# A change to a kernel

A Trainium2 kernel in raw Bass. Each change is traced through the code before it is run; then its result is given, and at the end why.

## The inputs

From the reference program:

~~~python
D_MODEL = 1024
BATCH = 1
SEQ = 1024
DEPTH = 2
DEC_BATCH = 8
DEC_SEQ = 1
PAST_LEN = 2048
PAGE_SIZE = 128
A_HEADS = 4
A_DK = 128
A_DV = 128
HGRN_CHUNK = 64
B_HEADS = 8
B_KV_HEADS = 2
B_GROUP = B_HEADS // B_KV_HEADS
B_HD = 64
L_CMP = 32
D_CMP = 16
CMP_HID = 64
L_SLC = 64
N_SEL = 16
WINDOW = 512
Q_BLOCK = 128
SEL_FORCE = 1e9
CONV_DIM = D_MODEL
CONV_W = 3
D_FF = 2816
EPS = 1e-6
N_A = (DEPTH + 1) // 2
N_C = DEPTH // 2
AB_MIX = A_HEADS * A_DV + B_HEADS * B_HD
KV_W = 2 * B_KV_HEADS * B_HD
AB_SPLIT = (A_HEADS * A_DK, A_HEADS * A_DK, A_HEADS * A_DV, A_HEADS * A_DV,
            B_HEADS * B_HD, KV_W, KV_W, KV_W, 3 * B_HEADS)
AB_IN = sum(AB_SPLIT)
kernel_name = 'hgrn2_nsa_shortconv_convffn_step'
_drawn_inputs = setup_inputs
def setup_inputs(seed: int = 0) -> dict:
    key = jax.random.key(seed)
    ks = iter(jax.random.split(key, 32))
    def nrm(shape, scale):
        return jax.random.normal(next(ks), shape, jnp.float32) * scale
    def gain(shape):
        return 1.0 + nrm(shape, 0.05)
    n_pages = PAST_LEN // PAGE_SIZE
    n_used = DEC_BATCH * n_pages
    n_pool = (5 * n_used + 3) // 4
    wb = min(WINDOW, PAST_LEN)
    page_table = jax.random.permutation(next(ks), n_pool)[:n_used].reshape(DEC_BATCH, n_pages).astype(jnp.int32)
    return {
        'x_prompt': nrm((BATCH, SEQ, D_MODEL), 1.0),
        'x_sample': nrm((DEC_BATCH, DEC_SEQ, D_MODEL), 1.0),
        'cache_cmp_kv': nrm((n_pool, PAGE_SIZE, N_A, 2, B_KV_HEADS, B_HD), 1.0),
        'cache_slc_kv': nrm((n_pool, PAGE_SIZE, N_A, 2, B_KV_HEADS, B_HD), 1.0),
        'state_win_kv': nrm((N_A, DEC_BATCH, wb, 2, B_KV_HEADS, B_HD), 1.0),
        'state_hgrn': nrm((N_A, DEC_BATCH, A_HEADS, A_DK, A_DV), 0.5),
        'state_sconv': nrm((N_C, DEC_BATCH, CONV_W - 1, CONV_DIM), 1.0),
        'state_ffn': nrm((DEPTH, DEC_BATCH, CONV_W - 1, 2 * D_FF), 1.0),
        'page_table': page_table,
        'norm_mix': gain((DEPTH, D_MODEL)),
        'norm_ffn': gain((DEPTH, D_MODEL)),
        'norm_final': gain((D_MODEL,)),
        'ab_w_in': nrm((N_A, D_MODEL, AB_IN), D_MODEL ** -0.5),
        'ab_w_out': nrm((N_A, AB_MIX, D_MODEL), AB_MIX ** -0.5),
        'hgrn_lb_logits': nrm((N_A + 1, A_HEADS * A_DK), 0.5),
        'hgrn_norm': gain((N_A, A_HEADS * A_DV)),
        'cmp_pe': nrm((N_A, 2, L_CMP, B_HD), 0.5),
        'cmp_w1': nrm((N_A, 2, L_CMP * B_HD, CMP_HID), (L_CMP * B_HD) ** -0.5),
        'cmp_w2': nrm((N_A, 2, CMP_HID, B_HD), CMP_HID ** -0.5),
        'c_w_in': nrm((N_C, D_MODEL, 3 * CONV_DIM), D_MODEL ** -0.5),
        'c_conv': nrm((N_C, CONV_W, CONV_DIM), CONV_W ** -0.5),
        'c_w_out': nrm((N_C, CONV_DIM, D_MODEL), CONV_DIM ** -0.5),
        'ffn_up': nrm((DEPTH, D_MODEL, 2 * D_FF), D_MODEL ** -0.5),
        'ffn_conv': nrm((DEPTH, CONV_W, 2 * D_FF), CONV_W ** -0.5),
        'ffn_down': nrm((DEPTH, D_FF, D_MODEL), D_FF ** -0.5),
    }
def setup_inputs(seed=0):
    import zlib
    import numpy as np
    out = dict(_drawn_inputs(seed))
    spreads = {}
    factors = {}
    for name, (base, spread) in spreads.items():
        noise = np.random.default_rng([zlib.crc32(name.encode()), seed]).standard_normal(out[name].shape)
        drawn = base * np.exp(spread * noise) if base else spread * noise
        out[name] = __import__('jax').numpy.asarray(drawn.astype(out[name].dtype))
    for name, factor in factors.items():
        out[name] = (out[name] * factor).astype(out[name].dtype)
    return out
~~~

## The kernel

This version passes the check below. Parts that the changes do not touch are left out, as marked.

~~~python
from contextlib import ExitStack, contextmanager
import numpy as np
# ... lines 3 to 8 stand in the diff
AX_X = mybir.AxisListType.X
ds = bass.ds
P = 128
D = 1024
KD = D // P
T = 1024
NB = 8
TT = T + NB
NC = T // P
TN = 3
TW = TT // TN
FF = 2816
KF = FF // P
KH = KF // 2
HA = 4
LEV = 7
HB, HD = 8, 64
# ... lines 26 to 34 left out
NSEL = 16
EPS = 1e-6
# ... lines 37 to 42 stand in the diff
    def up(self, instruction):
        instruction.then_inc(self.sem, 1)
        self.k += 1
    def settle(self):
        self.engine.wait_ge(self.sem, self.base + self.k)
    def link(self, instruction):
        self.up(instruction)
        self.settle()
    @contextmanager
    def turns(self, count, per):
        start = self.base + self.k
        with self.engine.Fori(0, count) as i:
            self.base, self.k = i * per + start, 0
            yield i
            assert self.k == per, f"the body raises {self.k} times, not {per}"
        self.base, self.k = start + count * per, 0
def at(i, per, first):
    return first if i is None else i * per + first
HEAD_TILES = 5
HEAD_PS = HEAD_TILES + 1 + 1 + NC + 1
PLAN = {}
PLAN_N = {}
def plan():
    u, w = 2, 0
    for name, tiles, chunks in (
        ("norm0", 1, 0), ("heads", HA * HEAD_PS, HA * HEAD_TILES), ("kv", 12, 6), ("gates", 1, 0),
        ("squeeze", 2 * (NB + 1), 0), ("sample", 8, 0),
        ("mix_out", KD, KD), ("norm1", 1, 0), ("up0", 2 * KF, 2 * KF), ("down0", KD, 2 * KD), ("norm2", 1, 0),
        ("conv_in", 3 * KD, 3 * KD), ("conv_out", KD, KD), ("norm3", 1, 0), ("up1", 2 * KF, 2 * KF), ("down1", KD, 2 * KD),
        ("norm4", 1, 0),
    ):
        PLAN[name] = (u, w)
        PLAN_N[name] = tiles
# ... lines 76 to 81 left out
def program(nc, x, wk8, wdn, small, cst, hmask, s_hgrn, wgate, pages, cmp_t, slc_kt, slc_v, win_kt, win_v, state_win,
            w1, w2, pe_t, csn, bias_w, bias_s, tri, table, table_c, s_ff, w_ff, s_sc, w_sc,
            o_y, o_hgrn_p, o_hgrn_s, o_cmp_p, o_slc_p, o_win_p, o_cmp_s, o_slc_s, o_win_s, o_sc, o_ff):
    with ExitStack() as ctx:
        def sb(name, shape, dt=F32):
            return ctx.enter_context(nc.sbuf_tensor(name, shape, dt))
        def sem(name):
            return ctx.enter_context(nc.semaphore(name))
        xT = sb("xT", [P, KD, TT])
        hT = sb("hT", [P, KD, TT])
        W = sb("W", [P, 2, WCH])
        R = sb("R", [P, 31900])
        sm = sb("sm", [P, NORMS * KD + 12])
        lb = sb("lb", [P, 5, HA])
        cs = sb("cs", [P, 4, P])
        eps = sb("eps", [P, 8])
# ... lines 98 to 100 left out
        def reg(at0, *shape):
            n = 1
            for s in shape:
                n *= s
            v = R[:, at0:at0 + n]
            if len(shape) == 2:
                v = v.rearrange("p (a b) -> p a b", b=shape[1])
            if len(shape) == 3:
                v = v.rearrange("p (a b c) -> p a b c", b=shape[1], c=shape[2])
            return v
        mix = reg(0, KD, TT)
# ... lines 112 to 123 left out
        S = reg(o + 15120, P)
# ... lines 125 to 151 left out
        SCO, RANK, SELB = (reg(30856 + n * NBLK, NBLK)[0:64] for n in range(3))
# ... lines 153 to 162 left out
        TAB, TABC = reg(15416, T + 640), reg(17080, NC, 64)
        SS = reg(17592, 3, 1792)
# ... lines 165 to 171 stand in the diff
        FS = reg(o, 2 * KF, 2, NB)
        FW = reg(o + 704, 2 * KF, 3)
        FO = reg(o + 836, 2 * KF, 2 * (NB + 1))
        CSS = reg(o + 1628, KD, 2, NB)
# ... lines 176 to 181 stand in the diff
        w_in = [sem(f"w_in{n}") for n in range(2)]
        ps_full = sem("ps_full")
        ps_free = [sem(f"ps_free{n}") for n in range(2)]
        sq_here = sem("sq_here")
        acc_here = sem("acc_here")
        h_here = sem("h_here")
# ... lines 188 to 207 left out
        half_used = sem("half_used")
# ... lines 209 to 241 left out
        pv_full = sem("pv_full")
        pv_free = sem("pv_free")
# ... lines 244 to 247 left out
        up_in = sem("up_in")
        y_here = sem("y_here")
        silu_here = sem("silu_here")
        z_here = sem("z_here")
        u_here = sem("u_here")
        st_here = sem("st_here")
        out_y = sem("out_y")
# ... lines 255 to 260 stand in the diff
        def wide(u):
            return bank(u)[:, :, 0:TW]
        def three(v):
            return v.rearrange("p (n m) -> p n m", n=TN)
        def wait_full(e, u, i=None, per=0):
            e.wait_ge(ps_full, at(i, per, u - 1))
        def wait_free(e, u, i=None, per=0):
            e.wait_ge(ps_free[u % 2], at(i, per // 2, u // 2))
        def wait_emptied(e, u, i=None, per=0):
            wait_free(e, u + 2, i, per)
        block = ctx.enter_context(nc.Block())
        U_N0, _ = PLAN["norm0"]
        U_H, W_H = PLAN["heads"]
        HP2, HT2 = 2 * HEAD_PS, 2 * HEAD_TILES
        U_KV, W_KV = PLAN["kv"]
# ... lines 276 to 281 stand in the diff
        groups = [-(-(i + 1 + min(i + 1, 5) + 1) // 4) for i in range(NC)]
        def blocks(i):
            wide_ones = ([("slc", t, (NC - 1 - i + t) * P) for t in range(i + 1)]
                         + [("win", t, T + (4 - i + t) * P) for t in range(max(0, i - 4), i + 1)])
            return wide_ones[:1] + [("cmp", 0, T + 640)] + wide_ones[1:]
        units = [(i, j, half) for i in range(NC) for j in range(HA) for half in range(2)]
        group_at = [0]
        for i, _, _ in units:
# ... lines 290 to 300 left out
        def pages_of(engine, first, what, dst, signal, free=lambda: None):
            with engine.Fori(0, NPG // 4) as j:
                pages = [engine.value_load(pg[0:1, ds(first + j * 4 + n, 1)], min_val=0, max_val=NPOOL - 1)
                         for n in range(4)]
                for n, page in enumerate(pages):
                    if n == 0:
                        free()
                    src = what[ds(page, 1)]
                    src = src.rearrange("a p b -> p a b" if len(what.shape) == 3 else "a p k b -> p (a k) b")
                    engine.dma_start(dst(j * 4 + n), src).then_inc(signal, 16)
# ... lines 311 to 317 left out
        def slc_pages(engine, b):
# ... lines 319 to 323 left out
            with engine.Fori(0, NB // 2 - 1) as i:
                pages_of(engine, i * (2 * NPG) + (b + 2) * NPG, slc_kt, key, kb_in[b],
                         lambda: engine.wait_ge(kb_used, at(i, 2, b + 1)))
            engine.wait_ge(rank_done, 1)
            pages_of(engine, b * NPG, slc_v, value, vb_in[b])
# ... lines 329 to 334 stand in the diff
                sp.dma_start(xT[:, k, :], x[:, k, :]).then_inc(x_in[k], 16)
            sp.dma_start(cs[:, :, :], cst).then_inc(c_in, 16)
            sp.dma_start(sm[:, :], small).then_inc(c_in, 16)
# ... lines 338 to 340 left out
            for w in range(2):
                sp.dma_start(W[:, w, 0:D], wk8[w]).then_inc(w_in[w], 16)
            with sp.Fori(0, HA // 2) as i:
                for hh in range(2):
                    for k in range(HEAD_TILES):
                        w = W_H + hh * HEAD_TILES + k
                        wait_full(sp, U_H + hh * HEAD_PS + k, i, HP2)
                        sp.dma_start(W[:, w % 2, 0:D].unsqueeze(1),
                                     wk8[ds(i * HT2 + (w + 2), 1)].rearrange("a p n -> p a n")
                                     ).then_inc(w_in[w % 2], 16)
            for n in range(6):
                wait_full(sp, kv_tile[n])
                sp.dma_start(W[:, n % 2, 0:D], wk8[W_KV + n + 2]).then_inc(w_in[n % 2], 16)
# ... lines 354 to 362 left out
            sp.wait_ge(mix_here, HA)
# ... lines 364 to 373 left out
            wait_full(sp, U_S + 7)
# ... lines 375 to 405 stand in the diff
            states(0)
# ... lines 407 to 433 stand in the diff
            sp.wait_ge(nat_out, 16 * 6)
# ... lines 435 to 439 left out
        def _(pool):
            pool.memset(eps[:, 0:1], EPS).then_inc(ps_free[0], 1)
            pool.memset(eps[:, 1:2], 0.0).then_inc(ps_free[1], 1)
            pool.memset(eps[:, 2:3], 0.0).then_inc(acc_here, 2)
            pool.memset(eps[:, 3:4], 0.0).then_inc(sn_out, 16)
# ... lines 445 to 450 stand in the diff
                    h = i * 2 + hh
                    pool.dma_start(SL, s_hgrn[:, ds(h, 1)].rearrange("b a k v -> k (b a) v")).then_inc(sl_in, 16)
                    pool.wait_ge(f_here, at(i, 2, hh + 1))
                    pool.tensor_tensor(KT, ones[:, 0:1].to_broadcast([P, TT]), FT, ALU.subtract).then_inc(k_here, 1)
                    pool.wait_ge(k_here, at(i, 2, hh + 1))
                    wait_emptied(pool, u + 1, i, HP2)
                    for lev in range(LEV):
# ... lines 458 to 462 left out
                        pool.tensor_tensor(g[:, :, 1, :], g[:, :, 1, :], q[:, :, 1, :], ALU.mult).then_inc(g_here, 1)
                    pool.wait_ge(s_here, at(i, 2 * (NC + 1), hh * (NC + 1) + 1))
                    pool.tensor_tensor(QE, QE, QT[:, 0:T], ALU.mult)
                    pool.wait_ge(exp_here, at(i, 2 * (LEV + 2), (hh + 1) * (LEV + 2)))
                    pool.tensor_tensor(KE, KE, KT[:, 0:T], ALU.mult).then_inc(g_here, 1)
                    pool.wait_ge(sn_here, at(i, 2, hh + 1))
            pool.dma_start(o_win_s[:, 0:WIN - 1], state_win[:, 1:WIN]).then_inc(win_copied, 16)
            pool.wait_ge(mix_here, HA)
# ... lines 471 to 478 left out
            for n, (i, _, _) in enumerate(units):
# ... lines 480 to 497 stand in the diff
                    pool.wait_ge(u_here, at(i, 2, 2 * KF + n + 1))
                    o18 = CO[:, ds(t, 1), :]
                    smp = o18[:, :, 2:2 + 2 * NB].rearrange("p a (b r) -> p a b r", r=2)
# ... lines 501 to 508 stand in the diff
            act.activation(lb[:, 1:3, :], lb[:, 1:3, :], ACT.Exp).then_inc(lb_exp, 1)
            for k in range(KD):
                act.wait_ge(x_in[k], 16)
                act.wait_ge(acc_here, k + 1)
                act.activation(SQ[k % 2], xT[:, k, :], ACT.Square).then_inc(sq_here, 1)
            wait_full(act, U_N0)
            act.activation(three(RS), wide(U_N0), ACT.Sqrt, bias=eps[:, 0:1]).then_inc(ps_free[U_N0 % 2], 1)
            with act.Fori(0, HA // 2) as i:
                for hh in range(2):
# ... lines 518 to 520 left out
                    act.activation(three(FT), wide(u), ACT.Sigmoid).then_inc(ps_free[u % 2], 1)
# ... lines 522 to 524 left out
                    act.activation(three(QT), wide(u + 1), ACT.Copy).then_inc(ps_free[(u + 1) % 2], 1)
                    act.wait_ge(a_here, at(i, 2 * NC, (hh + 1) * NC))
# ... lines 527 to 538 left out
                    act.activation(three(mix[:, ds(h + HA, 1), :].rearrange("p a n -> p (a n)")), wide(u + 4), ACT.Copy,
                                   scale=HD ** -0.5).then_inc(ps_free[u % 2], 1)
# ... lines 541 to 567 left out
            def turn(n):
                u = kv_turn[n]
                wait_full(act, u)
                act.activation(turned[n], bank(u)[:, 0:2, :].rearrange("p a b -> p (a b)"), ACT.Copy)
                act.activation(SNT[0:NB, n, :], bank(u)[0:NB, 2, 0:P], ACT.Copy).then_inc(ps_free[u % 2], 1)
                wait_emptied(act, u)
                rows = turned[n].rearrange("p (c d) -> p c d", d=P)
                if n >= 4:
                    rows = rows[:, NC - WIN // P:]
                act.dma_start(kv_out[n].rearrange("(c p) d -> p c d", p=P), rows).then_inc(nat_out, 16)
                act.dma_start(kv_out_s[n], SNT[0:NB, n, :]).then_inc(snat_out, 16)
# ... lines 579 to 604 left out
            for n, (row, c) in enumerate(((PC[:, 0:NCS], 0), (SW, 2), (SX, 1))):
                act.wait_ge(sx_max, n + 1)
                act.activation(row, row, ACT.Exp, bias=NM[:, c:c + 1], accum_out=DS[:, c:c + 1]).then_inc(sx_exp, 1)
            def first(n, i, j, half):
# ... lines 609 to 613 left out
            def heads_out(pair):
                i, j = pair // HA, pair % HA
                act.wait_ge(pv_full, 2 * pair + 2)
                act.activation(mix[:, HA + j, i * P:(i + 1) * P], PS[:, 6 + pair % 2, 0:P], ACT.Copy).then_inc(pv_free, 1)
            def second(n, i, j, half):
                for g in range(groups[i]):
                    m = len(blocks(i)[4 * g:4 * g + 4])
                    act.wait_ge(t_full, group_at[n] + g + 1)
                    act.activation(PT[:, half, 4 * g * P:(4 * g + m) * P], PS[:, 4 + (group_at[n] + g) % 2, 0:m * P], ACT.Copy
                                   ).then_inc(t_free, 1)
                if half == 0 and n:
                    heads_out(n // 2 - 1)
# ... lines 626 to 670 stand in the diff
            dve.memset(ACC, 0.0).then_inc(dve_done, 1)
            own.k += 1
            dve.wait_ge(c_in, 16 * 5)
            lg = sm[:, NORMS * KD:NORMS * KD + 8].rearrange("p (a h) -> p a h", a=2)
            own.link(dve.tensor_tensor(lb[:, 0, :], lg[:, 0, :], lg[:, 1, :], ALU.max))
            dve.tensor_tensor(lb[:, 1, :], lg[:, 0, :], lb[:, 0, :], ALU.subtract)
            dve.tensor_tensor(lb[:, 2, :], lg[:, 1, :], lb[:, 0, :], ALU.subtract).then_inc(lb_sum, 1)
# ... lines 678 to 682 left out
            for k in range(KD):
                dve.wait_ge(sq_here, k + 1)
                dve.wait_ge(acc_here, k + 2)
                dve.tensor_tensor(ACC, ACC, SQ[k % 2], ALU.add).then_inc(acc_here, 1)
# ... lines 687 to 799 left out
            other, mine = SCO.unsqueeze(1).to_broadcast(square), SCO.unsqueeze(2).to_broadcast(square)
# ... lines 801 to 843 left out
            def first(n, i, j, half):
# ... lines 845 to 856 left out
            def second(n, i, j, half):
                rg = RG[:, n % 3, :]
                dve.wait_ge(ex_here, n + 1)
                dve.reciprocal(rg, DG[:, n % 3, :]).then_inc(rd_here, 1)
# ... lines 861 to 863 left out
                if i == 0:
                    dve.scalar_tensor_tensor(rg[:, 0:1], rg[:, 0:1], VALID, gate[:, 0:1], ALU.mult, ALU.mult)
                    dve.tensor_tensor(rg[:, 1:3], rg[:, 1:3], gate[:, 1:3], ALU.mult).then_inc(rg_here, 1)
                else:
                    dve.tensor_tensor(rg, rg, gate, ALU.mult).then_inc(rg_here, 1)
# ... lines 869 to 873 left out
            attention(1, first, second)
            dve.wait_ge(pv_full, len(units))
            dve.wait_ge(nat_out, 16 * 6)
            dve.wait_ge(snat_out, 16 * 6)
# ... lines 878 to 900 stand in the diff
                own.up(dve.scalar_tensor_tensor(y[:, 0:T], row[:, 0:T], weight(0), y[:, 0:T], ALU.mult, ALU.add))
                ins = dve.scalar_tensor_tensor(y[:, T:TT], old(0), weight(0), y[:, T:TT], ALU.mult, ALU.add)
                if last is None:
                    own.link(ins)
# ... lines 905 to 950 stand in the diff
                pe.wait_ge(c_in, 16 * 5)
                pe.wait_ge(acc_here, 2 + KD * (n + 1))
                wait_free(pe, u)
                for m in range(TN):
                    ins = pe.matmul(wide(u)[:, m, :], mean_d, ACC[:, m * TW:(m + 1) * TW], start=True, stop=True)
                ins.then_inc(ps_full, 1)
            def tile(u, w, src, i=None, up=0, wp=0, ready=0):
                wait_free(pe, u, i, up)
                pe.wait_ge(w_in[w % 2], at(i, 8 * wp, 16 * (w // 2 + 1)))
                for k in range(KD):
                    if ready:
                        pe.wait_ge(h_here, ready + k)
# ... lines 963 to 967 left out
            pe.wait_ge(h_here, KD)
# ... lines 969 to 1024 left out
            def turn(n):
                u = kv_turn[n]
                wait_free(pe, u)
                wait_emptied(pe, kv_tile[n])
                ps = bank(u)
                for c in range(NC):
                    pe.transpose(ps[:, c // 4, (c % 4) * P:(c % 4 + 1) * P], held[n][:, c * P:(c + 1) * P], ident)
                pe.transpose(ps[0:NB, 2, 0:P], held[n][:, T:TT], ident).then_inc(ps_full, 1)
# ... lines 1033 to 1138 left out
            def first(n, i, j, half):
# ... lines 1140 to 1180 left out
                values(groups[i] - 1).then_inc(pv_full, 1)
            wait_free(pe, U_S + 8)
# ... lines 1183 to 1227 stand in the diff
    import concourse.bacc as bacc
    from concourse.bass_utils import run_bass_kernel_spmd as run
# ... lines 1230 to 1239 left out
    chunks = []
# ... lines 1241 to 1247 left out
    three = np.stack([r(KD), KD + r(KD), 2 * KD + r(KD)], 1).reshape(-1)
# ... lines 1249 to 1265 left out
    row = r(NB * HB)
# ... lines 1267 to 1334 left out
~~~

## The check

Each version is built for the chip and then run in the instruction-level simulator with its race detector on. The run must end, and the outputs must be finite and agree with the reference within bounds. A version can fail by a data race, a semaphore race, a deadlock, NaN or inf, wrong values, a read of memory that it has not written, or a refusal by the build. The simulator fills memory that was never written with NaN and refuses most reads of bytes that still belong to an earlier tile.

## Change 1, to the kernel above

~~~diff
--- before.py
+++ after.py
@@ -3,6 +3,7 @@
 import concourse.bass as bass
 from concourse import mybir
 F32 = mybir.dt.float32
+F16 = mybir.dt.float16
 I32 = mybir.dt.int32
 ALU = mybir.AluOpType
 ACT = mybir.ActivationFunctionType
@@ -37,6 +38,7 @@
 FAR = 1e30
 WCH = KH * P
 NORMS = 5
+UNIT = 64.0
 class Chain:
     def __init__(self, engine, sem):
         self.engine, self.sem, self.base, self.k = engine, sem, 0, 0
@@ -165,7 +167,6 @@
         PT = reg(22968, 2, 14 * P)
         NG, DG, RG = (reg(26552 + 9 * n, 3, 3) for n in range(3))
         Z = reg(0, KF, TT)
-        CY = reg(0, KD, TT)
         U = [reg(WK + n * WKW, WKW) for n in range(2)]
         Y = [reg(WK + (2 + n) * WKW, TT) for n in range(2)]
         o = WK + 4 * WKW
@@ -176,6 +177,13 @@
         CSW = reg(o + 1756, KD, 3)
         CO = reg(o + 1780, KD, 2 * (NB + 1))
         SQ = [reg(WK + n * WKW + 2, TT) for n in range(2)]
+        FWD = reg(31668, 2 * KF)
+        def halves(v):
+            return v.bitcast(F16)
+        H2 = halves(hT[:, :, :].rearrange("p a b -> p (a b)")).rearrange("p (k s n) -> p k s n", s=2, n=TT)
+        Z2 = halves(reg(0, KF * TT)).rearrange("p (k s n) -> p k s n", s=2, n=TT)
+        W2H = halves(reg(28852, 2 * WCH)).rearrange("p (w s n) -> p w s n", w=2, s=2)
+        HN = reg(0, KD, TT)
         ACC, RS = reg(WK + 2 * WKW, TT), reg(WK + 3 * WKW, TT)
         x_in = [sem(f"x_in{k}") for k in range(KD)]
         c_in = sem("c_in")
@@ -255,6 +263,20 @@
         out_st = sem("out_st")
         pb_here = sem("pb_here")
         sw_here = sem("sw_here")
+        wh_here = sem("wh_here")
+        w_split = sem("w_split")
+        t_here = sem("t_here")
+        hi_here = sem("hi_here")
+        lo_even = sem("lo_even")
+        lo_odd = sem("lo_odd")
+        mix_hi = sem("mix_hi")
+        mix_a = sem("mix_a")
+        mix_b = sem("mix_b")
+        zm_here = sem("zm_here")
+        zhi_here = sem("zhi_here")
+        cy_here = sem("cy_here")
+        cy_hi = sem("cy_hi")
+        fwd_here = sem("fwd_here")
         dve_done, act_done, pool_done = sem("dve_done"), sem("act_done"), sem("pool_done")
         def bank(u):
             return PS[:, 3 * (u % 2):3 * (u % 2) + 3, :]
@@ -276,6 +298,7 @@
         U_G, _ = PLAN["gates"]
         U_C, _ = PLAN["squeeze"]
         U_S, _ = PLAN["sample"]
+        _, W_M = PLAN["mix_out"]
         kv_tile = [U_KV] + [U_KV + 2 * n - 1 for n in range(1, 6)]
         kv_turn = [U_KV + 2 * n + 2 for n in range(5)] + [U_KV + 11]
         xc_in, kb_in, vb_in = (xc_in0, xc_in1), (kb_in0, kb_in1), (vb_in0, vb_in1)
@@ -329,6 +352,20 @@
             with engine.Fori(0, NB // 2 - 1) as i:
                 pages_of(engine, i * (2 * NPG) + (b + 2) * NPG, slc_v, value, vb_in[b],
                          lambda: engine.wait_ge(vb_used, at(i, 2, b + 1)))
+        STEP, at_step = {}, 0
+        for name, steps in (("mix_out", KD), ("up0", 2 * KF), ("down0", 2 * KD), ("conv_in", 3 * KD), ("conv_out", KD),
+                            ("up1", 2 * KF), ("down1", 2 * KD)):
+            STEP[name] = at_step
+            at_step += steps
+        def split_high(act, c, i=None, per=0, width=D):
+            n = c % 2
+            act.wait_ge(w_in[n], at(i, 8 * per, 16 * ((W_M + c) // 2 + 1)))
+            act.activation(W2H[:, n, 0, 0:width], W[:, n, 0:width], ACT.Copy, scale=UNIT).then_inc(wh_here, 1)
+        def split_low(dve, c, i=None, per=0, width=D):
+            n = c % 2
+            dve.wait_ge(wh_here, at(i, per, c + 1))
+            dve.scalar_tensor_tensor(W2H[:, n, 1, 0:width], W[:, n, 0:width], UNIT, W2H[:, n, 0, 0:width],
+                                     ALU.mult, ALU.subtract).then_inc(w_split, 1)
         @block.sync
         def _(sp):
             for k in range(KD):
@@ -375,31 +412,28 @@
             sp.dma_start(TAB, table).then_inc(tab_in, 16)
             sp.dma_start(TABC, table_c).then_inc(tab_in, 16)
             sp.wait_ge(pv_full, len(units))
-            def after_tiles(u, n, index, following):
+            def after_tiles(name, index, following):
+                c, n = STEP[name], PLAN_N[name]
                 with sp.Fori(0, n // 2 - 1) as i:
                     for k in range(2):
-                        wait_full(sp, u + k, i, 2)
+                        sp.wait_ge(w_split, at(i, 2, c + k + 1))
                         sp.dma_start(W[:, k, 0:D].unsqueeze(1),
                                      wk8[ds(i * 2 + (index + 2 + k), 1)].rearrange("a p n -> p a n")
                                      ).then_inc(w_in[k], 16)
                 for k in range(2):
-                    wait_full(sp, u + n - 2 + k)
-                    if following is not None:
-                        sp.dma_start(W[:, k, 0:following.shape[2]], following[k]).then_inc(w_in[k], 16)
-            def after_down(u, tiles_before, chunks, following):
+                    sp.wait_ge(w_split, c + n - 2 + k + 1)
+                    sp.dma_start(W[:, k, 0:following.shape[2]], following[k]).then_inc(w_in[k], 16)
+            def after_down(name, chunks, following):
+                c = STEP[name]
                 with sp.Fori(0, KD - 1) as i:
-                    sp.wait_ge(half_used, at(i, 1, tiles_before + 1))
-                    sp.dma_start(W[:, 0, :].unsqueeze(1), chunks[ds(i * 2 + 2, 1)].rearrange("a p n -> p a n")
-                                 ).then_inc(w_in[0], 16)
-                    wait_full(sp, u, i, 1)
-                    sp.dma_start(W[:, 1, :].unsqueeze(1), chunks[ds(i * 2 + 3, 1)].rearrange("a p n -> p a n")
-                                 ).then_inc(w_in[1], 16)
-                sp.wait_ge(half_used, tiles_before + KD)
+                    for k in range(2):
+                        sp.wait_ge(w_split, at(i, 2, c + k + 1))
+                        sp.dma_start(W[:, k, :].unsqueeze(1), chunks[ds(i * 2 + 2 + k, 1)].rearrange("a p n -> p a n")
+                                     ).then_inc(w_in[k], 16)
                 if following is not None:
-                    sp.dma_start(W[:, 0, 0:D], following[0]).then_inc(w_in[0], 16)
-                wait_full(sp, u + KD - 1)
-                if following is not None:
-                    sp.dma_start(W[:, 1, 0:D], following[1]).then_inc(w_in[1], 16)
+                    for k in range(2):
+                        sp.wait_ge(w_split, c + 2 * KD - 1 + k)
+                        sp.dma_start(W[:, k, 0:D], following[k]).then_inc(w_in[k], 16)
             def states(layer):
                 sp.dma_start(FS, s_ff[layer]).then_inc(up_in, 16)
                 sp.dma_start(FW, w_ff[layer]).then_inc(up_in, 16)
@@ -407,27 +441,27 @@
             sp.dma_start(CSS, s_sc).then_inc(up_in, 16)
             sp.dma_start(CSW, w_sc).then_inc(up_in, 16)
             i8 = PLAN["mix_out"][1]
-            after_tiles(PLAN["mix_out"][0], KD, i8, wk8[i8 + KD:i8 + KD + 2])
+            after_tiles("mix_out", i8, wk8[i8 + KD:i8 + KD + 2])
             i8 += KD
-            after_tiles(PLAN["up0"][0], 2 * KF, i8, wdn[0, 0:2])
+            after_tiles("up0", i8, wdn[0, 0:2])
             sp.wait_ge(st_here, 2 + 2 * KF)
             sp.dma_start(o_ff[0], FO).then_inc(out_st, 16)
             i8 += 2 * KF
-            after_down(PLAN["down0"][0], 0, wdn[0], wk8[i8:i8 + 2])
+            after_down("down0", wdn[0], wk8[i8:i8 + 2])
             sp.wait_ge(out_st, 16)
             states(1)
-            after_tiles(PLAN["conv_in"][0], 3 * KD, i8, wk8[i8 + 3 * KD:i8 + 3 * KD + 2])
+            after_tiles("conv_in", i8, wk8[i8 + 3 * KD:i8 + 3 * KD + 2])
             i8 += 3 * KD
             sp.wait_ge(st_here, 2 + 2 * KF + KD)
             sp.dma_start(o_sc, CO).then_inc(out_st, 16)
-            after_tiles(PLAN["conv_out"][0], KD, i8, wk8[i8 + KD:i8 + KD + 2])
+            after_tiles("conv_out", i8, wk8[i8 + KD:i8 + KD + 2])
             i8 += KD
-            after_tiles(PLAN["up1"][0], 2 * KF, i8, wdn[1, 0:2])
+            after_tiles("up1", i8, wdn[1, 0:2])
             sp.wait_ge(st_here, 2 + 4 * KF + KD)
             sp.dma_start(o_ff[1], FO).then_inc(out_st, 16)
-            after_down(PLAN["down1"][0], KD, wdn[1], None)
+            after_down("down1", wdn[1], None)
             for k in range(KD):
-                sp.wait_ge(h_here, 4 * KD + k + 1)
+                sp.wait_ge(h_here, KD + k + 1)
                 sp.dma_start(o_y[:, k, :], hT[:, k, :]).then_inc(out_y, 16)
             sp.wait_ge(out_y, 16 * KD)
             sp.wait_ge(out_st, 16 * 3)
@@ -445,6 +479,7 @@
             pool.memset(eps[:, 4:5], 0.0).then_inc(s_out, 16)
             pool.memset(eps[:, 5:6], 0.0).then_inc(st_here, 2)
             pool.memset(eps[:, 6:7], 0.0).then_inc(z_here, 1)
+            pool.memset(eps[:, 7:8], 0.0).then_inc(cy_here, 1)
             with pool.Fori(0, HA // 2) as i:
                 for hh in range(2):
                     u = U_H + hh * HEAD_PS
@@ -480,18 +515,35 @@
                 part = SS[:, n % 3, spans(i)[0][1]]
                 pool.wait_ge(rg_here, n + 1)
                 pool.tensor_scalar(part, part, RG[:, n % 3, 1:2], None, ALU.mult).then_inc(p_here, 1)
-            def ffn_rows(before):
+                if n % 8 == 4 and n // 8 < HA:
+                    k = n // 8
+                    pool.tensor_copy(H2[:, k, 0, :], mix[:, k, :]).then_inc(mix_hi, 1)
+                    pool.wait_ge(mix_hi, k + 1)
+                    pool.tensor_tensor(H2[:, k, 1, :], mix[:, k, :], H2[:, k, 0, :], ALU.subtract).then_inc(mix_a, 1)
+            def ffn_rows(tiles, pairs):
                 with pool.Fori(0, KF // 2) as i:
-                    for n in range(4):
-                        t = i * 4 + n
-                        pool.wait_ge(u_here, at(i, 4, before + n + 1))
-                        o18 = FO[:, ds(t, 1), :]
-                        smp = o18[:, :, 2:2 + 2 * NB].rearrange("p a (b r) -> p a b r", r=2)
-                        pool.tensor_copy(o18[:, :, 0:2], U[n % 2][:, T:T + 2].unsqueeze(1))
-                        pool.tensor_copy(smp[:, :, :, 1], U[n % 2][:, T + 2:T + 2 + NB].unsqueeze(1))
-                        pool.tensor_copy(smp[:, :, :, 0], FS[:, ds(t, 1), 1, :]).then_inc(st_here, 1)
+                    for p in range(2):
+                        for n in range(2):
+                            k = 2 * p + n
+                            t = i * 4 + k
+                            pool.wait_ge(u_here, at(i, 4, tiles + k + 1))
+                            o18 = FO[:, ds(t, 1), :]
+                            smp = o18[:, :, 2:2 + 2 * NB].rearrange("p a (b r) -> p a b r", r=2)
+                            pool.tensor_copy(o18[:, :, 0:2], U[n][:, T:T + 2].unsqueeze(1))
+                            pool.tensor_copy(smp[:, :, :, 1], U[n][:, T + 2:T + 2 + NB].unsqueeze(1))
+                            pool.tensor_copy(smp[:, :, :, 0], FS[:, ds(t, 1), 1, :]).then_inc(st_here, 1)
+                        row = Z2[:, ds(i * 2 + p, 1), :, :]
+                        pool.wait_ge(zhi_here, at(i, 2, pairs + p + 1))
+                        pool.tensor_tensor(row[:, :, 1, :], Y[0].unsqueeze(1), row[:, :, 0, :], ALU.subtract
+                                           ).then_inc(z_here, 1)
+            def low_halves(norm):
+                for k in range(1, KD, 2):
+                    pool.wait_ge(hi_here, KD * (norm - 1) + k + 1)
+                    pool.tensor_tensor(H2[:, k, 1, :], HN[:, k, :], H2[:, k, 0, :], ALU.subtract).then_inc(lo_odd, 1)
             pool.wait_ge(up_in, 16 * 4)
-            ffn_rows(0)
+            low_halves(1)
+            ffn_rows(0, 0)
+            low_halves(2)
             with pool.Fori(0, KD // 2) as i:
                 for n in range(2):
                     t = i * 2 + n
@@ -501,8 +553,13 @@
                     pool.tensor_copy(o18[:, :, 0:2], U[n][:, T:T + 2].unsqueeze(1))
                     pool.tensor_copy(smp[:, :, :, 1], U[n][:, T + 2:T + 2 + NB].unsqueeze(1))
                     pool.tensor_copy(smp[:, :, :, 0], CSS[:, ds(t, 1), 1, :]).then_inc(st_here, 1)
+                    row = Z2[:, ds(t, 1), :, :]
+                    pool.wait_ge(cy_hi, at(i, 2, n + 1))
+                    pool.tensor_tensor(row[:, :, 1, :], Y[1].unsqueeze(1), row[:, :, 0, :], ALU.subtract
+                                       ).then_inc(cy_here, 1)
             pool.wait_ge(up_in, 16 * 6)
-            ffn_rows(2 * KF + KD)
+            low_halves(3)
+            ffn_rows(2 * KF + KD, KF)
         @block.scalar
         def _(act):
             act.wait_ge(lb_sum, 1)
@@ -626,45 +683,95 @@
             act.wait_ge(ob_here, 1)
             attention(1, first, second)
             heads_out(len(units) // 2 - 1)
-            def stage_squares(name, norm, tiles):
-                act.wait_ge(st_here, 2 + tiles)
-                u = PLAN[name][0]
-                with act.Fori(0, KD // 2) as i:
-                    for n in range(2):
-                        act.wait_ge(acc_here, at(i, 2, KD * norm + n + 1))
-                        wait_emptied(act, u + n, i, 2)
-                        act.activation(SQ[n].unsqueeze(1), xT[:, ds(i * 2 + n, 1), :], ACT.Square).then_inc(sq_here, 1)
+            for k in range(2):
+                split_high(act, k)
+            act.wait_ge(pv_free, HA * NC)
+            for k in range(HA, 2 * HA):
+                act.activation(H2[:, k, 0, :], mix[:, k, :], ACT.Copy).then_inc(mix_hi, 1)
+            def squares(k, n, norm, i):
+                act.wait_ge(acc_here, at(i, 2, KD * norm + n + 1))
+                act.activation(SQ[n].unsqueeze(1), xT[:, ds(k, 1), :], ACT.Square).then_inc(sq_here, 1)
+            def after_norm(norm):
                 u = PLAN[f"norm{norm}"][0]
                 wait_full(act, u)
                 act.activation(three(RS), wide(u), ACT.Sqrt, bias=eps[:, 0:1]).then_inc(ps_free[u % 2], 1)
+                if norm < 4:
+                    for k in range(KD):
+                        act.wait_ge(t_here, KD * (norm - 1) + k + 1)
+                        act.activation(H2[:, k, 0, :], HN[:, k, :], ACT.Copy).then_inc(hi_here, 1)
+            def stage_squares(name, norm, tiles):
+                act.wait_ge(st_here, 2 + tiles)
+                u, c = PLAN[name][0], STEP[name]
+                with act.Fori(0, KD // 2) as i:
+                    for n in range(2):
+                        wait_full(act, u + n, i, 2)
+                        split_high(act, c + n + 2, i, 2)
+                        wait_emptied(act, u + n, i, 2)
+                        squares(i * 2 + n, n, norm, i)
+                after_norm(norm)
+            def down_squares(name, norm, tiles, halves_before, last=False):
+                act.wait_ge(st_here, 2 + tiles)
+                u, c = PLAN[name][0], STEP[name]
+                def turn(i, widths):
+                    for n in range(2):
+                        if widths[n]:
+                            act.wait_ge(half_used, at(i, 2, halves_before + n + 1))
+                            split_high(act, c + 2 * n + 2, i, 4, widths[n])
+                            wait_full(act, u + n, i, 2)
+                            split_high(act, c + 2 * n + 3, i, 4, widths[n])
+                        wait_emptied(act, u + n, i, 2)
+                        squares(i * 2 + n, n, norm, i)
+                with act.Fori(0, KD // 2 - 1) as i:
+                    turn(i, (WCH, WCH))
+                turn(KD // 2 - 1, (WCH, None if last else D))
+                after_norm(norm)
             def ffn_up(name, tiles, pairs):
-                u = PLAN[name][0]
-                with act.Fori(0, KF // 2) as i:
+                u, c = PLAN[name][0], STEP[name]
+                def turn(i, widths):
                     for p in range(2):
                         for n in range(2):
-                            t = u + 2 * p + n
+                            k = 2 * p + n
+                            t = u + k
                             wait_full(act, t, i, 4)
+                            split_high(act, c + k + 2, i, 4, widths[p])
                             act.wait_ge(z_here, at(i, 2, pairs + p + 1))
                             act.wait_ge(st_here, at(i, 4, tiles + 2 * p + n + 1))
-                            act.activation(three(U[n][:, 2:2 + TT]), wide(t), ACT.Copy).then_inc(u_here, 1)
-                            act.activation(three(Y[n]), wide(t), ACT.Copy, scale=FW[:, ds(i * 4 + 2 * p + n, 1), 2]
+                            act.activation(three(U[n][:, 2:2 + TT]), wide(t), ACT.Copy, scale=1 / UNIT).then_inc(u_here, 1)
+                            act.activation(three(Y[n]), wide(t), ACT.Copy, scale=FWD[:, ds(i * 4 + k, 1)]
                                            ).then_inc(ps_free[t % 2], 1)
                         act.wait_ge(y_here, at(i, 2, pairs + p + 1))
                         act.activation(Y[0], Y[0], ACT.Silu).then_inc(silu_here, 1)
+                        act.wait_ge(zm_here, at(i, 2, pairs + p + 1))
+                        act.activation(Z2[:, ds(i * 2 + p, 1), 0, :], Y[0].unsqueeze(1), ACT.Copy).then_inc(zhi_here, 1)
+                with act.Fori(0, KF // 2 - 1) as i:
+                    turn(i, (D, D))
+                turn(KF // 2 - 1, (D, WCH))
+            def last_tap(n, sent):
+                act.wait_ge(up_in, 16 * sent)
+                act.activation(FWD, FW[:, :, 2], ACT.Copy, scale=1 / UNIT).then_inc(fwd_here, 1)
+                act.wait_ge(fwd_here, n)
             stage_squares("mix_out", 1, 0)
-            act.wait_ge(up_in, 16 * 4)
+            last_tap(1, 4)
             ffn_up("up0", 0, 0)
-            stage_squares("down0", 2, 2 * KF)
-            u = PLAN["conv_in"][0]
+            down_squares("down0", 2, 2 * KF, 0)
+            u, c = PLAN["conv_in"][0], STEP["conv_in"]
             with act.Fori(0, KD // 2) as i:
                 for n in range(2):
+                    v = u + 3 * n
+                    wait_full(act, v, i, 6)
+                    split_high(act, c + 3 * n + 2, i, 6)
                     act.wait_ge(u_here, at(i, 2, 2 * KF + n))
-                    wait_full(act, u + 3 * n, i, 6)
-                    act.activation(three(Y[0]), wide(u + 3 * n), ACT.Copy).then_inc(ps_free[(u + 3 * n) % 2], 1)
+                    act.activation(three(Y[0]), wide(v), ACT.Copy, scale=1 / UNIT).then_inc(ps_free[v % 2], 1)
+                    wait_full(act, v + 1, i, 6)
+                    split_high(act, c + 3 * n + 3, i, 6)
+                    wait_full(act, v + 2, i, 6)
+                    split_high(act, c + 3 * n + 4, i, 6)
+                    wait_emptied(act, v + 2, i, 6)
+                    act.activation(Z2[:, ds(i * 2 + n, 1), 0, :], Y[1].unsqueeze(1), ACT.Copy).then_inc(cy_hi, 1)
             stage_squares("conv_out", 3, 2 * KF + KD)
-            act.wait_ge(up_in, 16 * 6)
+            last_tap(2, 6)
             ffn_up("up1", 2 * KF + KD, KF)
-            stage_squares("down1", 4, 4 * KF + KD)
+            down_squares("down1", 4, 4 * KF + KD, KD, last=True)
         @block.vector
         def _(dve):
             own = Chain(dve, dve_done)
@@ -878,23 +985,51 @@
             for n in range(2):
                 ins = dve.memset(U[n][:, 0:2], 0.0)
             ins.then_inc(pad_here, 1)
+            for k in range(2):
+                split_low(dve, k)
+            dve.wait_ge(mix_a, HA)
+            for k in range(HA, 2 * HA):
+                dve.wait_ge(mix_hi, k + 1)
+                dve.tensor_tensor(H2[:, k, 1, :], mix[:, k, :], H2[:, k, 0, :], ALU.subtract).then_inc(mix_b, 1)
+            def add_tile(u, k, n, norm, i):
+                wait_full(dve, u + n, i, 2)
+                t = xT[:, ds(k, 1), :].rearrange("p a (n m) -> p (a n) m", n=TN)
+                dve.scalar_tensor_tensor(t, wide(u + n), 1 / UNIT, t, ALU.mult, ALU.add).then_inc(ps_free[(u + n) % 2], 1)
+                dve.wait_ge(sq_here, at(i, 2, KD * norm + n + 1))
+                dve.wait_ge(acc_here, at(i, 2, KD * norm + n + 2))
+                dve.tensor_tensor(ACC, ACC, SQ[n], ALU.add).then_inc(acc_here, 1)
+            def normed(norm):
+                wait_emptied(dve, PLAN[f"norm{norm}"][0])
+                own.link(dve.reciprocal(RS, RS))
+                for k in range(KD):
+                    to = HN if norm < 4 else hT
+                    dve.scalar_tensor_tensor(to[:, k, :], xT[:, k, :], sm[:, norm * KD + k:norm * KD + k + 1], RS,
+                                             ALU.mult, ALU.mult).then_inc(t_here if norm < 4 else h_here, 1)
+                    if norm < 4 and k % 2:
+                        dve.wait_ge(hi_here, KD * (norm - 1) + k)
+                        dve.tensor_tensor(H2[:, k - 1, 1, :], HN[:, k - 1, :], H2[:, k - 1, 0, :], ALU.subtract
+                                          ).then_inc(lo_even, 1)
             def residual(name, norm):
-                u = PLAN[name][0]
+                u, c = PLAN[name][0], STEP[name]
                 own.link(dve.memset(ACC, 0.0))
                 with dve.Fori(0, KD // 2) as i:
                     for n in range(2):
-                        wait_full(dve, u + n, i, 2)
-                        t = xT[:, ds(i * 2 + n, 1), :].rearrange("p a (n m) -> p (a n) m", n=TN)
-                        dve.tensor_tensor(t, t, wide(u + n), ALU.add).then_inc(ps_free[(u + n) % 2], 1)
-                        dve.wait_ge(sq_here, at(i, 2, KD * norm + n + 1))
-                        dve.wait_ge(acc_here, at(i, 2, KD * norm + n + 2))
-                        dve.tensor_tensor(ACC, ACC, SQ[n], ALU.add).then_inc(acc_here, 1)
-                u = PLAN[f"norm{norm}"][0]
-                wait_emptied(dve, u)
-                own.link(dve.reciprocal(RS, RS))
-                for k in range(KD):
-                    dve.scalar_tensor_tensor(hT[:, k, :], xT[:, k, :], sm[:, norm * KD + k:norm * KD + k + 1], RS,
-                                             ALU.mult, ALU.mult).then_inc(h_here, 1)
+                        split_low(dve, c + n + 2, i, 2)
+                        add_tile(u, i * 2 + n, n, norm, i)
+                normed(norm)
+            def down_residual(name, norm, last=False):
+                u, c = PLAN[name][0], STEP[name]
+                own.link(dve.memset(ACC, 0.0))
+                def turn(i, widths):
+                    for n in range(2):
+                        if widths[n]:
+                            for k in range(2):
+                                split_low(dve, c + 2 * n + 2 + k, i, 4, widths[n])
+                        add_tile(u, i * 2 + n, n, norm, i)
+                with dve.Fori(0, KD // 2 - 1) as i:
+                    turn(i, (WCH, WCH))
+                turn(KD // 2 - 1, (WCH, None if last else D))
+                normed(norm)
             def taps(y, row, old, weight, last=None):
                 own.up(dve.scalar_tensor_tensor(y[:, 0:T], row[:, 1:1 + T], weight(1), y[:, 0:T], ALU.mult, ALU.add))
                 own.link(dve.scalar_tensor_tensor(y[:, T:TT], old(1), weight(1), y[:, T:TT], ALU.mult, ALU.add))
@@ -905,46 +1040,53 @@
                 else:
                     ins.then_inc(last, 1)
             def ffn_up(name, tiles, pairs):
-                u = PLAN[name][0]
-                with own.turns(KF // 2, 14) as i:
+                u, c = PLAN[name][0], STEP[name]
+                def turn(i, widths):
                     for p in range(2):
                         for n in range(2):
                             t = 2 * p + n
+                            split_low(dve, c + t + 2, i, 4, widths[p])
                             wait_emptied(dve, u + t, i, 4)
                             dve.wait_ge(u_here, at(i, 4, tiles + t + 1))
                             taps(Y[n], U[n], lambda r: FS[:, ds(i * 4 + t, 1), r, :].rearrange("p a b -> p (a b)"),
                                  lambda r: FW[:, ds(i * 4 + t, 1), r], None if n else y_here)
                         dve.wait_ge(silu_here, at(i, 2, pairs + p + 1))
-                        dve.tensor_tensor(Z[:, ds(i * 2 + p, 1), :], Y[0].unsqueeze(1), Y[1].unsqueeze(1), ALU.mult
-                                          ).then_inc(z_here, 1)
+                        dve.tensor_tensor(Y[0], Y[0], Y[1], ALU.mult).then_inc(zm_here, 1)
+                with own.turns(KF // 2 - 1, 14) as i:
+                    turn(i, (D, D))
+                turn(KF // 2 - 1, (D, WCH))
             residual("mix_out", 1)
             ffn_up("up0", 0, 0)
             dve.wait_ge(z_here, 1 + KF)
-            residual("down0", 2)
-            u = PLAN["conv_in"][0]
+            down_residual("down0", 2)
+            u, c = PLAN["conv_in"][0], STEP["conv_in"]
             with own.turns(KD // 2, 8) as i:
                 for n in range(2):
                     t = i * 2 + n
                     v = u + 3 * n
+                    split_low(dve, c + 3 * n + 2, i, 6)
                     wait_full(dve, v + 1, i, 6)
                     wait_emptied(dve, v, i, 6)
                     dve.wait_ge(st_here, at(i, 2, 2 * KF + n + 1))
-                    dve.tensor_tensor(three(U[n][:, 2:2 + TT]), three(Y[0]), wide(v + 1), ALU.mult
-                                      ).then_inc(u_here, 1)
+                    dve.scalar_tensor_tensor(three(U[n][:, 2:2 + TT]), wide(v + 1), 1 / UNIT, three(Y[0]),
+                                             ALU.mult, ALU.mult).then_inc(u_here, 1)
+                    split_low(dve, c + 3 * n + 3, i, 6)
                     dve.wait_ge(u_here, at(i, 2, 2 * KF + n + 1))
+                    dve.wait_ge(cy_here, at(i, 2, n + 1))
                     dve.tensor_scalar(Y[1], U[n][:, 2:2 + TT], CSW[:, ds(t, 1), 2], None, ALU.mult
                                       ).then_inc(ps_free[(v + 1) % 2], 1)
                     wait_emptied(dve, v + 1, i, 6)
                     taps(Y[1], U[n], lambda r: CSS[:, ds(t, 1), r, :].rearrange("p a b -> p (a b)"),
                          lambda r: CSW[:, ds(t, 1), r])
+                    split_low(dve, c + 3 * n + 4, i, 6)
                     wait_full(dve, v + 2, i, 6)
-                    dve.tensor_tensor(CY[:, ds(t, 1), :].rearrange("p a (n m) -> p (a n) m", n=TN), three(Y[1]),
-                                      wide(v + 2), ALU.mult).then_inc(ps_free[v % 2], 1)
-            wait_emptied(dve, PLAN["conv_out"][0] - 1)
+                    dve.scalar_tensor_tensor(three(Y[1]), wide(v + 2), 1 / UNIT, three(Y[1]), ALU.mult, ALU.mult
+                                             ).then_inc(ps_free[v % 2], 1)
+            dve.wait_ge(cy_here, 1 + KD)
             residual("conv_out", 3)
             ffn_up("up1", 2 * KF + KD, KF)
             dve.wait_ge(z_here, 1 + 2 * KF)
-            residual("down1", 4)
+            down_residual("down1", 4, last=True)
         @block.tensor
         def _(pe):
             def norm(u, n):
@@ -1183,45 +1325,49 @@
             wait_free(pe, U_S + 9)
             attention(2, first, second)
             pe.wait_ge(pv_free, HA * NC)
-            def stage(name, src, count=None, source_sem=None, base=0):
-                u, w = PLAN[name]
-                n = PLAN_N[name]
-                with pe.Fori(0, n // 2) as i:
+            def product(u, n, f, src, first, last):
+                for half, others in ((0, (0, 1)), (1, (0,))):
+                    weights = W2H[:, n, half, f * P:(f + 1) * P]
+                    for m in range(TN):
+                        for other in others:
+                            ins = pe.matmul(wide(u)[:, m, :], weights, src[:, other, m * TW:(m + 1) * TW],
+                                            start=(first and half == other == 0), stop=(last and half == 1))
+                return ins
+            def stage(name, src, ready):
+                u, c = PLAN[name][0], STEP[name]
+                with pe.Fori(0, PLAN_N[name] // 2) as i:
                     for k in range(2):
                         wait_free(pe, u + k, i, 2)
-                        pe.wait_ge(w_in[(w + k) % 2], at(i, 16, 16 * ((w + k) // 2 + 1)))
+                        pe.wait_ge(w_split, at(i, 2, c + k + 1))
                         for f in range(KD):
-                            if k == 0 and source_sem is not None:
-                                pe.wait_ge(source_sem, base + f + 1)
-                            for m in range(TN):
-                                ins = pe.matmul(wide(u + k)[:, m, :], W[:, (w + k) % 2, f * P:(f + 1) * P],
-                                                src[:, f, m * TW:(m + 1) * TW], start=(f == 0), stop=(f == KD - 1))
+                            if k == 0:
+                                ready(f)
+                            ins = product(u + k, k, f, src[:, f], f == 0, f == KD - 1)
                         ins.then_inc(ps_full, 1)
             def down(name, base):
-                u, w = PLAN[name]
+                u, c = PLAN[name][0], STEP[name]
                 with pe.Fori(0, KD // 2) as i:
                     for k in range(2):
                         wait_free(pe, u + k, i, 2)
                         for n in range(2):
-                            pe.wait_ge(w_in[n], at(i, 32, 16 * ((w + 2 * k) // 2 + 1)))
+                            pe.wait_ge(w_split, at(i, 4, c + 2 * k + n + 1))
                             for f in range(KH):
                                 g = n * KH + f
                                 if k == 0:
                                     pe.wait_ge(z_here, base + g + 2)
-                                for m in range(TN):
-                                    ins = pe.matmul(wide(u + k)[:, m, :], W[:, n, f * P:(f + 1) * P],
-                                                    Z[:, g, m * TW:(m + 1) * TW], start=(g == 0), stop=(g == KF - 1))
+                                ins = product(u + k, n, f, Z2[:, g], g == 0, g == KF - 1)
                             ins.then_inc(ps_full if n else half_used, 1)
-            stage("mix_out", mix)
+            def normed(norm):
+                return lambda f: pe.wait_ge((lo_even, lo_odd)[f % 2], (norm - 1) * KD // 2 + f // 2 + 1)
+            stage("mix_out", H2, lambda f: pe.wait_ge(*((mix_a, f + 1) if f < HA else (mix_b, f - HA + 1))))
             norm(PLAN["norm1"][0], 1)
-            stage("up0", hT, source_sem=h_here, base=KD)
+            stage("up0", H2, normed(1))
             down("down0", 0)
             norm(PLAN["norm2"][0], 2)
-            stage("conv_in", hT, source_sem=h_here, base=2 * KD)
-            wait_emptied(pe, PLAN["conv_out"][0] - 1)
-            stage("conv_out", CY)
+            stage("conv_in", H2, normed(2))
+            stage("conv_out", Z2, lambda f: pe.wait_ge(cy_here, f + 2))
             norm(PLAN["norm3"][0], 3)
-            stage("up1", hT, source_sem=h_here, base=3 * KD)
+            stage("up1", H2, normed(3))
             down("down1", KF)
             norm(PLAN["norm4"][0], 4)
 def kernel(**inputs):
~~~

### Trace

1. Hunks in order.
   - F16 and `UNIT = 64.0`.
   - `CY` goes. `FWD`, `H2` (on hT), `Z2`, `W2H` and `HN` come.
   - Fourteen semaphores, `W_M`, `STEP`, `split_high`, `split_low`.
   - sp: `after_tiles`/`after_down` wait on `w_split`; the final `h_here` base changes.
   - pool: `cy_here` seed, halves of mix rows 0-3 in attention, `ffn_rows` makes low halves of z, `low_halves`, conv low halves.
   - act: high halves, `FWD`, scales 1/64.
   - dve: low halves, `add_tile`, `normed`, `down_residual`, in-place products.
   - pe: `product` with three fp16 matmuls per pair; waits on `w_split`, `lo_even`/`lo_odd`, `mix_a`/`mix_b`, `cy_here`.

2. Shapes. `H2`: 8·1032 fp32 = 16512 halves = 8·2·1032. `Z2`: 22704 words = 22·2·1032 halves. `W2H`: words 28852..31668, 5632 halves = 2·2·1408. `FWD`: 31668..31712, below 31900. `CO` ends at o+1924; o depends on WK and WKW, whose lines are left out. The largest weight slice, f=10, ends at 1408. All fit their views.

3. Chunk counting. Heads give 20 chunks and kv 6, so `W_M` = 26. `STEP` is 0, 8, 52, 68, 92, 100, 144, total 160. `split_high(0)` waits w_in[0] ≥ 16·14; chunk 26 is the 14th even chunk, and the kv loop's last loads are chunks 26 and 27. In a loop of `per` steps each w_in gains 16·per/2 = 8·per, matching the text.

4. Widths and order. mix_out i=0 splits chunks 2,3; i=3 splits 8,9, the first of up0, width D. up0's last turn (i=10) splits c+42, c+43 at D and c+44, c+45 at WCH: down0's first. down0 splits c+4i+2n+2 and +3; i=3, n=0 gives c+14, c+15 at WCH, n=1 gives c+16, c+17 at D. conv_in ends at 18+3+4 = 25 past c, conv_out's second chunk. down1 skips the last pair. The same sequence on dve keeps `wh_here` and `w_split` in chunk order.

5. Can sp overwrite W before both halves are taken? `after_tiles` waits `at(i, 2, c + k + 1)`, the low split of chunk c+2i+k, which itself waited on `wh_here`. The final wait of `after_down` is c+15+k, chunk c+14+k. Closed by `sp.wait_ge(w_split, c + 2 * KD - 1 + k)`.

6. Can a split overwrite `W2H` while PE reads it? In tile stages act does `wait_full(act, u + n, i, 2)` before chunk +2 of the same parity. In down, chunk c+2n+2 follows `half_used` and c+2n+3 follows `wait_full`. `half_used` bases are 0 and KD, with one increment per tile. dve writes the low half only after `wh_here`. Ordered.

7. Deadlock in down? act waits for half 0 and splits; PE's half 1 needs chunk c+1, split earlier; full lets act split c+3; dve then adds and empties, and act squares. No cycle. In conv_in, the dve split c+3n+4 needs act past `wait_full(v+2)`. PE reaches v+2 with its chunk c+3n+2 split first in the same step and with v emptied by act. sp's `st_here` waits come after its loads of the following stage's first chunks, so they hold nothing back.

8. `mix_hi` is raised by pool (4) and act (4). Could act satisfy pool's wait at k=3? Pool does k=3 at unit 28 and raises `p_here` for 29 afterwards. act increments only after the last `heads_out`, which needs `pv_full` of unit 63, downstream of those. dve first waits `mix_a` ≥ 4, then `mix_hi` ≥ 5. One history only.

9. mix rows 0-3 are taken by pool after `pool.wait_ge(mix_here, HA)`. Rows 4-7 are taken by act after `act.wait_ge(pv_free, HA * NC)`. Other users of hT in attention, and most of those of words above 28852, are on left-out lines. In particular act does not wait `nat_out` before `split_high`, while dve waits it before the pads. sp already writes words from o after `pv_full`, but that does not settle 28852 and up. Nothing printed places `turned` or `SNT` there.

10. Norms. dve writes HN[k] and raises `t_here`; act copies after count 8(norm−1)+k+1; dve at odd k waits `hi_here` ≥ 8(norm−1)+k, covering row k−1 and its own HN write. Pool takes odd rows after count k+1. PE row f waits 4(norm−1)+f//2+1. HN overlays mix and Z2, but `normed` begins after `wait_emptied` of the norm tile, which follows every PE read. For norm 4, `h_here` goes from 8 to 16, and sp waits KD+k+1.

11. Feed-forward. `z_here` starts at 1. Act waits pairs+p+1 before rewriting Y: the earlier pair's low half is done. dve multiplies in place into Y[0] and raises `zm_here`; act copies high, raises `zhi_here`; pool subtracts, raises `z_here`. PE row g waits base+g+2, exactly row g's count. ACC aliases Y[0], and `dve.wait_ge(z_here, 1 + KF)` covers pool's last read. SQ aliases U; act waits `st_here` and has passed `zm_here`.

12. Chain counts: taps with `y_here` raise 3, without 4; two pairs make 14. The unrolled last turn works with integer base. conv_in makes 2·4 = 8. The assertion holds.

13. conv_in: Y[1] is rewritten only after `cy_here` ≥ 2i+n+1 (seed 1), when pool has finished the previous row. act's copy follows `wait_emptied(v+2)`, the final product. `dve.wait_ge(cy_here, 1 + KD)` protects ACC and RS. `conv_out` waits f+2. HN under Z2 rows 0-7 is dead, since conv_in tiles needed all low halves.

14. `FWD` is filled after `up_in` ≥ 64, then 96; `fwd_here` 1, 2. Scaling: weights ×64; each consumer applies 1/64 once: U copy, FWD, add_tile, conv Y[0], both conv products. Weights near 0.03 become about 2, safe in fp16; the dropped low·low term is about 2^-22 relative.

15. PSUM flags. Each m is its own bank (344 fp32). `start=(first and half == other == 0)` fires once per bank, before its other matmuls; the Trainium skill on PSUM says a later start would clear the bits of the whole bank. Stop comes on half 1. Operands: both fp16, and dve ops have one PSUM input. Pool touches only SBUF, as that skill requires.

16. Weighing. No certain fault was found. The riskiest new access is act's early write of `W2H` over attention-time memory, closed in the printed lines by `act.wait_ge(pv_full, 2 * pair + 2)` in `heads_out`; hidden aliases of that range and of hT leave a residue of a data race. The forecast is a pass.

Verdict before the run: it passes the check (chance of passing: 77 in 100).

### Result

The version passed the check.

## Why change 1 passed

A near version failed with a data race:

~~~text
RaceCondition: Single-core race (core 0)
READ(R) without proper synchronization with prior op WRITE(R) which is Activation instruction #578, but this READ is only synchronized with Activation instructions through #577.
Prior Instruction I-3903 : ACT Activation wait:S[pv_full]>=64 out=[dt.float32@R_set+8120:[[31900, 128], [1, 128]]] in=[dt.float32@PS_set+3584:[[4096, 128], [1, 128]], 0, 1, 0] func=ActivationFunctionType.Copy  update:S[pv_free]++1
Current Instruction I-3911 : ACT Activation out=[dt.float16@hT_set+14448:[[16512, 128], [1, 1032]]] in=[dt.float32@R_set+7224:[[31900, 128], [1, 1032]], 0, 1, 0] func=ActivationFunctionType.Copy  update:S[mix_hi]++1
~~~

From that version to this one:

~~~diff
--- before.py
+++ after.py
@@ -686,4 +686,5 @@
             for k in range(2):
                 split_high(act, k)
+            act.wait_ge(pv_free, HA * NC)
             for k in range(HA, 2 * HA):
                 act.activation(H2[:, k, 0, :], mix[:, k, :], ACT.Copy).then_inc(mix_hi, 1)
~~~

The place most easily broken is the handover inside the Activation queue at the end of attention. `heads_out(len(units) // 2 - 1)` is pair 31, so i = 7 and j = 3. It writes `mix[:, HA+j, i*P:(i+1)*P]`, row 7, from word 7·1032 + 7·128 = 8120. The new loop over `range(HA, 2 * HA)` then reads whole rows on the same engine, and at k = 7 it reads words 7224 to 8255, which contain that block.

`act.wait_ge(pv_free, HA * NC)` keeps this right. `heads_out` is the printed raiser of `pv_free`, once per pair, so 32 means that all 32 copies have completed.

The near version lacks only that line. Its message names exactly this pair: I-3903 writes `R_set+8120` and raises `pv_free`, and I-3911 reads `R_set+7224` into `hT_set+14448`, which is 7·2064. The waits inside the two `split_high` calls are on `w_in`, not on `pv_free`.

Before change 1 the printed consumer of `mix` was PE, behind `pe.wait_ge(pv_free, HA * NC)`. That wait orders PE only.

The deciding rule comes from the message: program order on the Activation engine does not order a read after a write. The Trainium skill measures stale same-engine reads on VectorE, and on ScalarE for an accumulator output used as the next scale. It also says that one intervening DVE op removed the VectorE case. Here five activations stand between the write and the read of row 7 (two in the `split_high` calls and the copies of rows 4 to 6), and neither version was run on a chip, so harm there is not shown.

The trace in hindsight. The forecast was right. Step 9 decided it, stating that rows 4-7 are taken by act after `act.wait_ge(pv_free, HA * NC)`. It did not say that the last writer is act's own `heads_out`, nor that row 7 is the exposed row. Step 16 ranked the early write of `W2H` as riskiest instead, so the sharpest risk was closed without being weighed. Steps 2, 9 and 16 left aliases of hT, of the words from 28852 and of the `o` regions to left-out lines. The pass settles, for the simulator, that no race or overlap was found there.

To carry over. When a change adds a read of a buffer on the engine that last wrote it, look for a wait or an explicit drain on that engine that covers that last write. A wait held by the buffer's earlier reader on another engine does not by itself cover the new one.
